# A change to a kernel

A Trainium2 kernel in raw Bass. Each change is traced through the code before it is run; then its result is given, and at the end why.

## The inputs

From the reference program:

~~~python
D_MODEL = 1024
BATCH = 1
SEQ = 256
DEPTH = 2
HEAD_DIM = 64
EPS = 1e-6
DA_HEADS = 4
DA_QK = HEAD_DIM
DA_V = 2 * HEAD_DIM
DA_WIDTH = DA_HEADS * DA_V
Q_BLOCK = 128
ROPE_THETA = 500000.0
ROT_DIM = HEAD_DIM // 4
SC_WIDTH = 256
SC_GROUPS = 4
CONV_W = 3
GLA_HEADS = 4
GLA_DK = 32
GLA_DV = 64
GLA_KW = GLA_HEADS * GLA_DK
GLA_VW = GLA_HEADS * GLA_DV
GLA_GATE_RANK = 16
GLA_GATE_TEMP = 16.0
GLA_CHUNK = 64
MIX_WIDTH = DA_WIDTH + SC_WIDTH + GLA_VW
IN_SIZES = (DA_HEADS * 2 * DA_QK, DA_HEADS * 2 * DA_QK, DA_WIDTH,
            SC_WIDTH, SC_WIDTH, SC_WIDTH,
            GLA_KW, GLA_KW, GLA_VW, GLA_VW, GLA_GATE_RANK)
IN_WIDTH = 3088
PEER_HEADS = 8
PEER_NKEYS = 128
PEER_EXPERTS = PEER_NKEYS * PEER_NKEYS
PEER_HALF = 128
PEER_QDIM = 2 * PEER_HALF
PEER_TOPK = 16
PEER_TOKEN_BLOCK = 128
N_MIXERS = 2
N_ATTN_LAYERS = (DEPTH + 1) // 2
N_RET_LAYERS = DEPTH // 2
NORM_EPS = 1e-6
N_NORMS = 6
D_FF = 2816
DILATED_GROUPS = ((128, 1), (512, 4), (2048, 16))
H_A = 16
def setup_inputs(seed=0):
    out = dict(first_inputs(seed))
    for name, value in second_inputs(seed + 1).items():
        if name != "x":
            out[name + "_2"] = value
    return out
def setup_inputs(seed=0):
    import zlib
    import numpy as np
    out = dict(_drawn_inputs(seed))
    spreads = {}
    factors = {'gla_norm': 3.687, 'norm_ffn': 3.923}
    for name, (base, spread) in spreads.items():
        noise = np.random.default_rng([zlib.crc32(name.encode()), seed]).standard_normal(out[name].shape)
        drawn = base * np.exp(spread * noise) if base else spread * noise
        out[name] = __import__('jax').numpy.asarray(drawn.astype(out[name].dtype))
    for name, factor in factors.items():
        out[name] = (out[name] * factor).astype(out[name].dtype)
    return out
~~~

## The kernel

This version passes the check below. Parts that the changes do not touch are left out, as marked.

~~~python
import concourse.bass as bass
from concourse import mybir
from concourse.alu_op_type import AluOpType as ALU
from contextlib import ExitStack, contextmanager
import math
import numpy as np
f32 = mybir.dt.float32
u32 = mybir.dt.uint32
i32 = mybir.dt.int32
ACT = mybir.ActivationFunctionType
AX = mybir.AxisListType.X
P = 128
SEQ = 256
NT = SEQ // P
D = 1024
KD = D // P
# ... lines 17 to 49 left out
SLOT = KD * CH
C_ID, C_MASK, C_SEL, C_BD, C_IOTA, C_INV = 0, 128, 384, 388, 644, 660
C_N = 668
R_COS, R_SIN, R_RELF, R_MF, R_RELB, R_MB = 0, 256, 512, 1024, 1536, 2048
R_N = 2560
TOEPW = 576
ROWW = NG * TOEPW
RES = 4
STEPS = SEQ // RES
NBLOCK = 13
WINDOW = 12
PAIRS = AH // 2
COUPLES = PAIRS * NT
KEYS = 2 * SEQ
def constants():
    c = np.zeros((P, C_N), np.float32)
    c[:, C_ID:C_ID + P] = np.eye(P)
    q, k = np.arange(P)[:, None], np.arange(P)[None]
    c[:, C_MASK + P:C_MASK + 2 * P] = np.where(k <= q, 0.0, NEG)
    c[:, C_SEL:C_SEL + GH] = (q // GDK == np.arange(GH)[None]) * np.float32(GDK ** -0.5)
    c[:, C_BD:C_BD + SEQ] = (q // GDK == np.arange(GH * GDV)[None] // GDV)
    c[:, C_IOTA:C_IOTA + TOPK] = np.arange(TOPK)
    c[:, C_INV:C_INV + ROT] = np.float32(500000.0) ** (-np.arange(0, 2 * ROT, 2, dtype=np.float32) / np.float32(2 * ROT))
    r = np.zeros((P, R_N), np.float32)
    inv = (1.0 / (10000.0 ** np.linspace(0.0, 1.0, P, dtype=np.float32))).astype(np.float32)
    ang = inv[:, None] * np.arange(SEQ, dtype=np.float32)[None]
    r[:, R_COS:R_COS + SEQ] = np.cos(ang)
    r[:, R_SIN:R_SIN + SEQ] = np.sin(ang)
    for jt in range(NT):
        rel = np.arange(SEQ)[None] - (jt * P + np.arange(P)[:, None])
        s = slice(jt * SEQ, (jt + 1) * SEQ)
        r[:, R_RELF:R_MF][:, s] = np.maximum(rel, 0)
        r[:, R_MF:R_RELB][:, s] = rel >= 0
        r[:, R_RELB:R_MB][:, s] = np.maximum(-rel, 0)
        r[:, R_MB:R_N][:, s] = rel <= 0
    oh = np.zeros((NBUCKET + 1, ROWW), np.float32)
    groups = [0] * 7 + [1] * 3 + [2] * 3
    ahead = [3 - n for n in range(7)] + 2 * [1 - n for n in range(3)]
    for n in range(NBLOCK):
        dil = DIL[groups[n]]
        rel = RES * (STEPS - 1 - np.arange(2 * STEPS - 1)) + ahead[n]
        half, exact = NBUCKET // 2, NBUCKET // 4
        m = np.abs(rel)
        large = exact + (np.log(np.maximum(m, 1) / exact) / np.log(1024 / exact) * (half - exact)).astype(np.int64)
        large = np.minimum(large, half - 1)
        b = (rel > 0) * half + np.where(m < exact, m, large)
        b = np.where((rel % dil == 0) & (m <= RADIUS * dil), b, NBUCKET)
        oh[b, n * P + np.arange(2 * STEPS - 1)] = 1.0
    return {"tables": c, "ret_tables": r, "bucket_onehot": oh}
class Tally:
    def __init__(self, n=0):
        self.n, self.turns = n, []
    def at(self):
        v = self.n
        for reg, per in self.turns:
            v = reg * per + v
        return v
    def add(self, k=1):
        self.n += k
        return self.at()
    def one(self):
        self.n += 1
        return 1
@contextmanager
def turns(eng, trips, counted):
    with eng.Fori(0, trips) as i:
        before = {t: t.n for t in counted}
        for t, per in counted.items():
            t.turns.append((i, per))
        yield i
        for t, per in counted.items():
            assert t.n - before[t] == per, (t.n - before[t], per)
            t.turns.pop()
            t.n = before[t] + trips * per
PLAN = [("final", 0), ("swiglu", 0), ("dilated", 0), ("swiglu", 1), ("swiglu", 2), ("retention", 0), ("swiglu", 3)]
STAGES = DEPTH * NT
BANKED = 26
PICKS = PH * TOPK
SHARED = STAGES * PICKS - TOPK
LAG_V, LAG_DIAG, LAG_SUM = 18, 19, 21
# ... lines 130 to 138 stand in the diff
    "kdn": 42, "prod0": 42, "rope": 46, "prod1": 48, "lam": 50, "sc0": 63, "states": 64, "sc1": 66, "sm0": 67,
    "intra": 69, "sc2": 72, "inter": 74, "sm1": 75, "sc3": 80, "gstats": 82, "convz": 83, "sm2": 84, "conv": 86,
    "sm3": 89, "stats": 95, "stats2": 96, "o0a": 101, "o1a": 104, "sum2": 104, "normed2": 107, "hT2": 109,
    "tokens": 19, "final": 20, "pre": 24, "early": 28, "mul0": 50, "mul1": 61, "mul2": 74, "mul3": 87}
ACT_AT = {
    "hT": 26, "gate": 33, "p4b": 34, "exps": 36, "trg": 37, "p0b": 40, "decay0": 40, "decay1": 43, "kdn": 46,
    "p1b": 47, "trq": 56, "p5b": 58, "trk": 59, "lam": 60, "sc0": 66, "wts": 66, "sc1": 69, "av0": 71, "p2b": 73,
    "sc2": 75, "pv0": 76, "av1": 79, "p3b": 81, "sc3": 83, "pv1": 84, "trG": 85, "trc": 87, "av2": 88, "pv2": 89,
    "av3": 93, "pv3": 96, "stats": 96, "trO": 100, "hT2": 111, "q0b": 117, "qt0": 118, "qs0": 122, "q1b": 123,
    "qt1": 128, "q2b": 129, "qs1": 131, "qt2": 134, "q3b": 136, "qs2": 137, "qt3": 138, "qs3": 140,
    "tokens": 20, "columns": 35, "silu0": 48, "silu1": 59, "turn0": 63, "silu2": 72, "turn1": 76, "silu3": 85, "turn2": 88, "turn3": 96}
PE_AT = {
    "hT": 26, "tail": 28, "p4a": 30, "gate": 32, "p4b": 32, "trg": 36, "p0a": 37, "p0b": 39, "p1a": 42, "kdn": 46,
    "p1b": 46, "c0": 49, "p5a": 53, "trq": 56, "p5b": 57, "trk": 59, "c1": 60, "sc0": 65, "states": 65, "p2a": 66,
    "sc1": 68, "intra": 69, "av0": 71, "p2b": 72, "sc2": 74, "inter": 75, "pv0": 75, "p3a": 76, "av1": 79, "p3b": 80,
    "sc3": 82, "pv1": 83, "trG": 86, "trc": 87, "av2": 88, "pv2": 89, "o0b": 90, "av3": 93, "o1b": 93, "pv3": 96,
    "trO": 100, "o0a": 102, "o1a": 105, "hT2": 111, "q0a": 113, "q0b": 116, "qt0": 118, "q1a": 119, "qs0": 122,
    "q1b": 122, "q2a": 125, "qt1": 127, "q2b": 128, "qs1": 131, "q3a": 131, "qt2": 134, "q3b": 135, "qs2": 137,
    "qt3": 138, "qs3": 140,
    "columns": 33, "gate0a": 40, "gate0b": 45, "gate1a": 51, "gate1b": 56, "turn0": 61, "gate2a": 64, "gate2b": 69, "turn1": 74,
    "gate3a": 77, "gate3b": 82, "turn2": 87, "turn3": 94}
POOL_AT = {
    "sum": 26, "diff0": 41, "diff1": 44, "inter": 80, "stats": 100, "sum2": 111,
    "final": 22, "pre": 26}
BASE = [-PE_AT["qs0"] - 2, -6] + [PICKS * (i - 1) for i in range(2, STAGES + 1)]
FOR_ACT = ["hT0", "hT1", "p4", "gT", "p0", "kdT", "p1", "qT", "p5", "kT", "a0", "p2", "o0", "a1", "p3", "o1", "ogT", "cT",
           "a2", "o2", "a3", "o3", "oT", "xT0", "xT1", "q0", "t0", "s0", "q1", "t1", "q2", "s1", "t2", "q3", "s2", "t3", "s3"]
OPENING = ["hT0", "hT1", "p4", "gT", "p0", "p1", "qT", "kT", "p2", "kdT", "a0", "o0", "a1", "p5", "o1", "a2", "a3", "o2", "o3",
           "p3", "oT", "cT", "ogT", "xT0", "xT1", "q0", "t0", "s0", "q0b", "t0b", "s0b", "q1", "t1", "q2", "s1", "t2", "q3",
           "s2", "t3", "s3"]
OPENING_BANKS = (4, 2, 6, 3)
OPENING_ORDER = (4, 0, 1, 2, 5, 3)
def act_ring_bank(n):
    return OPENING_BANKS[n % len(OPENING_BANKS)] if n < len(OPENING) else 4 + 2 * (n % 2)
def map_bank(i, h):
    return 7 if i == 0 and h % 2 else 2 * (i % NT)
class Strewn:
    def __init__(self, stage, early, at):
        self.slots = (BASE[i] + at[name] for i in range(STAGES + 1) for name in (stage(i) if i < STAGES else early()))
        self.at = next(self.slots)
    def upto(self, slot):
        while self.at is not None and self.at <= slot:
            self.at = next(self.slots, None)
def program(nc, a, out, scratch, plan):
    ctx = ExitStack()
    with ctx:
        def sb(name, shape, dt=f32):
            return ctx.enter_context(nc.sbuf_tensor(name, shape, dt))
        def sem(name):
            return ctx.enter_context(nc.semaphore(name))
        x = sb("x", [P, NT, D])
        xn = sb("xn", [P, NT, D])
        hT = sb("hT", [P, KD, SEQ])
        grow = sb("grow", [P, 2, D])
        tab = sb("tab", [P, C_N])
        ident = tab[:, C_ID:C_ID + P]
        mask2 = tab[:, C_MASK:C_MASK + SEQ]
        ones = sb("ones", [P, CHUNK])
        mhalf = sb("mhalf", [P, 16])
        st = sb("st", [P, 64])
        junk = sb("junk", [P, D])
        ARENA = 42528
        arena = sb("arena", [P, ARENA])
        pos = [0]
        def part(*shape, at=None):
            if at is not None:
                pos[0] = at
            n = math.prod(shape)
            v = arena[:, pos[0]:pos[0] + n]
            pos[0] += n
            assert pos[0] <= ARENA, pos
            if len(shape) == 1:
                return v
            names = "abcde"[:len(shape)]
            return v.rearrange(f"p ({' '.join(names)}) -> p {' '.join(names)}", **dict(zip(names, shape)))
        w = part(2, SLOT, at=0)
        wh = part(NHALF, HALF, at=0)
        wd = part(3, 2, D)
        M = part(SUB_BLOCKS, SUB, SUB, at=2 * SLOT)
        assert pos[0] == 2 * SLOT + 4 * D
        def mixer_parts(flat):
            maps = flat[:, 0:4 * SEQ].rearrange("p (a m s) -> p a m s", a=2, m=2)
            heads = flat[:, 5 * SEQ:7 * SEQ].rearrange("p (h n) -> p h n", h=QH)
            return maps, flat[:, 4 * SEQ:5 * SEQ], heads, flat[:, 7 * SEQ:8 * SEQ].rearrange("p (h e) -> p h e", h=GH)
        later_parts = mixer_parts(arena[:, 2 * SLOT:2 * SLOT + 8 * SEQ])
        common = pos[0]
        lamrow = part(DEPTH, 4, QK)
        gainrow = part(DEPTH, P)
        glarow = part(DEPTH, GDV)
        convw = part(DEPTH, 2, 3)
        gatew = part(DEPTH, P)
        gateb = part(DEPTH)
        keyn = part(DEPTH, 2, P)
        wtail = part(DEPTH, KD, RANK)
        keyT = part(2, P)
        trig = part(6, NT, ROT)
        posf = part(NT)
        posi = part(NT).bitcast(i32)
        kint = part(NT, ROT).bitcast(i32)
        lrT = part(P)
        urow = part(RING, D)
        vrow = part(RING_V, D)
        bias_rows = vrow[:, 0:2, :].rearrange("p a n -> p (a n)")
# ... lines 242 to 248 stand in the diff
        rif = part(2, TOPK)
        cand = part(TOPK, TOPK)
        cand2 = part(TOPK * TOPK)
        csc = part(4, TOPK)
        caf = part(2, TOPK)
        oh = part(2, TOPK, TOPK)
        ef = part(2, TOPK)
        eidf = part(TOPK)
        hdot = part(4, TOPK)
        gel = part(4, TOPK)
        gex = part(4, TOPK)
        wgt = part(4, TOPK)
        rsm = part(4, 4)
        ri = part(2, TOPK).bitcast(u32)
        ci = part(TOPK).bitcast(u32)
        cab = part(2, TOPK).bitcast(u32)
        eid = part(4, TOPK).bitcast(u32)
        natural = pos[0]
        proj = part(5 * CH)
        vk = part(NT, CH)
        gT = part(2, P)
        qT = part(2, QH, P)
        kT = part(QH, SEQ)
        bT = part(2, P)
        zc = part(2, P + 2)
        stt = part(NCH, SEQ)
        kept_place.append(part(HALF))
        sgr = part(GH, GDV)
        zg, lg, cb, eb, qb, kd = (part(P) for _ in range(6))
        qsel = part(P, GH)
        atT = part(GH, CHUNK)
        kdn = part(P)
        rt = proj[:, 2 * CH:2 * CH + 4 * 16 * ROT].rearrange("p (a b e) -> p a b e", a=4, b=16)
        extra = part(EARLY - 2, SLOT, at=natural)
        hiddenT = part(EARLY, 2, SEQ)
        gated = part(2, FP)
        aN = part(2, SEQ, at=natural)
        aT = part(SEQ)
        cy = part(P)
        qn = part(CH, at=natural + 2 * CH)
        pq = part(4, P)
        hflat = hT[:, :, :].rearrange("p k s -> p (k s)")
        h1 = hflat[:, 0:KD * P].rearrange("p (k s) -> p k s", k=KD)
        diag = hflat[:, KD * P:KD * P + DIAGS * P].rearrange("p (d q) -> p d q", d=DIAGS)
        mid = junk[:, P:2 * P].rearrange("p (a c i) -> p a c i", a=2, c=2)
        qmid = junk[:, CH:CH + SUB * 2 * GH].rearrange("p (i h) -> p i h", h=GH)
        ptmp = part(2, CH, at=common)
        second = pos[0]
        ffh = part(2, 2, SEQ, at=second + D)
        products = part(4, KD // 2, 2, P)
        rowsums = part(4, KD // 2, P)
        tokens = part(2, 2 * NT, 2 * P)
        copies = part(2, 2, 2, 2 * P)
        shared = part(2 * P)
        hidden_sums = part(2, P)
        wd_rest = part(NPIECE - 3, 2, D)
        qk2 = part(2, 3 * KD, SEQ, at=second)
        qT2, kT2 = qk2[:, 0], qk2[:, 1]
        v2 = part(NT, NG * D)
        bias = part(4, WINDOW * STEPS)
        ssc = part(2, KEYS)
        pT2 = part(2, KEYS)
        oT = part(KD, SEQ)
        side_cols = part(4 * 3 * KD // 2 * ADH)
        four_cols = part(4, 2, KD // 2, P, at=SLOT + 5 * KD * P)
        assert pos[0] == second
        own_shared = part(2 * P, at=ARENA - 2 * P)
        wqk = arena[:, SLOT:SLOT + 2 * KD * P].rearrange("p (m k n) -> p m k n", m=2, k=KD)
        wv = arena[:, SLOT + 2 * KD * P:SLOT + 5 * KD * P].rearrange("p (g k n) -> p g k n", g=NG, k=KD)
        rtab = part(R_N, at=second)
        rq = part(KD, SEQ)
        rk = part(KD, SEQ)
        rvals = part(2, NT, CH)
        rgates = part(2, 2, NT, CH)
        dlg = part(8, 2 * RH)
        bns = part(4, 6)
        mv = part(4, 2)
        dec = part(RH, 4, SEQ)
        rp = part(2, 4, SEQ)
        rotating = pos[0]
# ... lines 329 to 335 left out
        part_cols = part(4, KD // 2, 2 * P, at=2 * SLOT)
# ... lines 337 to 373 left out
        h_ready = [sem(f"weight_half_ready_{s}") for s in range(NHALF)]
        h_free = [sem(f"weight_half_free_{s}") for s in range(NHALF)]
        kept_ready_w = [sem(f"kept_weights_ready_{n}") for n in range(len(KEPT))]
        kept_free = [sem(f"kept_weights_free_{n}") for n in range(len(KEPT))]
# ... lines 378 to 444 left out
        assert 2 * NHALF + len(params[1]) < 24
# ... lines 446 to 460 left out
        def downs_of(j):
            return wd[:, j] if j < 3 else wd_rest[:, j - 3]
# ... lines 463 to 479 left out
        third_place = {"dilated": arena[:, SLOT + 5 * KD * P:2 * SLOT + 5 * KD * P], "retention": arena[:, 2 * SLOT:3 * SLOT]}
# ... lines 481 to 492 left out
        def _(pe):
# ... lines 494 to 632 left out
            def half_chunk(o, part, first=0, between=None, kept=None):
                if kept is None:
                    n = halves.n
                    halves.add(1)
                    s = n % NHALF
                    pe.wait_ge(h_ready[s], 16 * (n // NHALF + 1))
                    wk = wh[:, s, :].rearrange("p (k n) -> p k n", n=CH)
                    after = h_free[s]
                else:
                    n, L, last = kept
                    pe.wait_ge(kept_ready_w[n], 16 * (L + 1))
                    wk = kept_place[n].rearrange("p (k n) -> p k n", n=CH)
# ... lines 645 to 679 left out
            def stage(i):
# ... lines 681 to 683 left out
                def kept_half(matrix, c, part):
                    piece = (matrix, c, part)
                    return (KEPT.index(piece), L, t == NT - 1) if piece in KEPT else None
# ... lines 687 to 752 left out
                def opening():
# ... lines 754 to 873 left out
                    pair = [(s0 + part) % NHALF for part in range(2)]
# ... lines 875 to 898 left out
                    for part in range(2):
                        n = s0 + part
                        pe.wait_ge(h_ready[n % NHALF], 16 * (n // NHALF + 1))
# ... lines 902 to 1163 left out
            def swiglu():
# ... lines 1165 to 1214 left out
                def down_of(j, ts, src):
                    for t in ts:
                        for m in range(2):
                            for half in range(2):
                                ins = nc.tensor.matmul(pb[:, 2 * t + half, :], src[:, m, t * P:(t + 1) * P],
                                                       wd[:, j % 3, m, half * CH:(half + 1) * CH],
# ... lines 1221 to 1349 left out
            def dilated():
# ... lines 1351 to 1440 left out
                def weighted(v):
# ... lines 1442 to 1448 left out
                    for j, (g, kt) in enumerate(((0, 0), (0, 1), (1, t), (2, t))):
                        for i in range(2):
                            h = 2 * pair + i
                            ins = nc.tensor.matmul(pb[i * ADH:(i + 1) * ADH, 2 + pair % 2, t * P:(t + 1) * P],
                                                   v2[:, kt, g * D + h * ADH:g * D + (h + 1) * ADH],
# ... lines 1454 to 1591 left out
        def _(dve):
# ... lines 1593 to 1607 left out
            def norm(dst=None, signal=True):
# ... lines 1609 to 1616 left out
                V.tensor_scalar(st[:, 2:4], st[:, 0:2], 1.0 / D, EPS, ALU.mult, ALU.add).then_inc(dve_pool, 1)
# ... lines 1618 to 1635 left out
            def post_norm(factor, last=False, ahead=None, stage_of=None):
# ... lines 1637 to 1645 left out
                for t in range(NT):
# ... lines 1647 to 1649 left out
                    elif t == 0:
# ... lines 1651 to 1653 left out
                        summed(1, 1, xn[:, 1, CH:D], pb[:, 3, :])
# ... lines 1655 to 1657 left out
                        summed(1, 1, xn[:, 1, CH:D], spare)
                        scaled(xn[:, 1, CH:D], 1, 1)
                        dve.wait_ge(pe_dve, tile_sums[0])
                        summed(0, 1, spare, pb[:, 2, :])
                        scaled(xn[:, 0, CH:D], 0, 1)
# ... lines 1663 to 1669 left out
                    V.tensor_scalar(st[:, 2 + t:3 + t], st[:, 12 + t:13 + t], 1.0 / D, EPS, ALU.mult, ALU.add).then_inc(dve_pool, 1)
# ... lines 1671 to 1686 left out
                    V.tensor_scalar(st[:, 6 + t:7 + t], st[:, t:t + 1], 1.0 / D, EPS, ALU.mult, ALU.add).then_inc(dve_pool, 1)
# ... lines 1688 to 1721 left out
            def stage(i):
# ... lines 1723 to 1732 left out
                def square(gain):
# ... lines 1734 to 1736 left out
                    V.tensor_scalar(st[:, 2:3], st[:, 0:1], 1.0 / D, EPS, ALU.mult, ALU.add).then_inc(dve_pool, 1)
# ... lines 1738 to 1920 left out
                def opening():
# ... lines 1922 to 1966 left out
                    V.tensor_scalar(st[:, 59:60], st[:, 58:59], 1.0 / D, EPS, ALU.mult, ALU.add).then_inc(dve_pool, 1)
# ... lines 1968 to 2115 left out
            def dot(n):
# ... lines 2117 to 2121 left out
                V.tensor_tensor_reduce(out=row, in0=row, in1=xn[:, n // PICKS % NT, :] if n < first else pflat[:, 0:D],
# ... lines 2123 to 2134 left out
            def square_of(t):
# ... lines 2136 to 2138 left out
                V.tensor_scalar(st[:, 2 + t:3 + t], st[:, t:t + 1], 1.0 / D, EPS, ALU.mult, ALU.add).then_inc(dve_pool, 1)
# ... lines 2140 to 2167 left out
            def first_block():
# ... lines 2169 to 2192 left out
                for n in range(SHARED, STAGES * PICKS):
# ... lines 2194 to 2196 left out
                    V.scalar_tensor_tensor(out=x[:, NT - 1, CH:D], in0=vrow[:, n % RING_V, CH:D],
                                           scalar=wgt[:, (heads - 1) % 4, n % TOPK:n % TOPK + 1], in1=x[:, NT - 1, CH:D],
# ... lines 2199 to 2714 left out
        def _(act):
# ... lines 2716 to 2733 left out
            rest = [junk[:, 0:CH], junk[:, CH:D], ptmp[:, 0, :], ptmp[:, 1, :]]
# ... lines 2735 to 3069 left out
            def swiglu(last=False):
# ... lines 3071 to 3153 left out
                A.activation(xn[:, 1, CH:D], pb[:, 2, :], ACT.Copy).then_inc(down_copied, 1)
# ... lines 3155 to 3459 left out
        def _(sp):
# ... lines 3461 to 3470 left out
            def chunk(mat, col, row=0):
                v = mat[row:row + D, :].rearrange("(k p) n -> p k n", p=P)
# ... lines 3473 to 3477 left out
            def half(mat, c, part, piece, i):
                src = mat[part * (D // 2):(part + 1) * (D // 2), c * CH:(c + 1) * CH].rearrange("(k p) n -> p k n", p=P)
                if piece in KEPT:
                    k = KEPT.index(piece)
# ... lines 3482 to 3485 left out
                    sp.dma_start(kept_place[k].rearrange("p (k n) -> p k n", n=CH), src).then_inc(kept_ready_w[k], 16)
                    return
                n, s = halves[0], halves[0] % NHALF
                halves[0] += 1
                if n >= NHALF:
                    sp.wait_ge(h_free[s], n // NHALF)
# ... lines 3492 to 3496 left out
            def first_block():
                for i in range(STAGES):
# ... lines 3499 to 3503 left out
                    for n, piece in enumerate(pieces):
                        half(mats[piece[0]], piece[1], piece[2], piece, i)
                        if i == 0 and n == NHALF - 1:
                            small(params[0], par2_ready)
                            sp.dma_start(x[:, 1, :], a["x"][0, P:2 * P, :]).then_inc(x_ready[1], 16)
                        if i == 0 and 2 * NHALF < n <= 2 * NHALF + len(params[1]):
                            small(params[1][n - 2 * NHALF - 1:n - 2 * NHALF], par3_ready)
                for s in range(NHALF):
                    sp.wait_ge(h_free[s], (halves[0] - s + NHALF - 1) // NHALF)
                for k in range(len(KEPT)):
                    sp.wait_ge(kept_free[k], DEPTH)
            def swiglu(l, s):
# ... lines 3516 to 3521 left out
                def down(j):
# ... lines 3523 to 3527 left out
                    sp.dma_start(wd[:, j % 3, :, :], wdn[:, j, :, :]).then_inc(wd_ready[j % 3], 16)
# ... lines 3529 to 3579 left out
            def retention():
                cols = [2 * D, D, D + CH, 0, CH]
                cols += [2 * D + d * RV + h * CH for h in range(RH) for d in range(3)][1:]
# ... lines 3583 to 3587 left out
                fill_third(third_place["retention"], a["ret_w_out_2"][0], CH, D)
                fill(chunk(a["ret_w_out_2"][0], 0, D))
# ... lines 3590 to 3613 left out
def kernel(**inputs):
# ... lines 3615 to 3622 left out
    out = nc.dram_tensor("out", (1, SEQ, D), f32, kind="ExternalOutput").ap()
# ... lines 3624 to 3626 left out
~~~

## The check

Each version is built for the chip and then run in the instruction-level simulator with its race detector on. The run must end, and the outputs must be finite and agree with the reference within bounds. A version can fail by a data race, a semaphore race, a deadlock, NaN or inf, wrong values, a read of memory that it has not written, or a refusal by the build. The simulator fills memory that was never written with NaN and refuses most reads of bytes that still belong to an earlier tile.

## Change 1, to the kernel above

~~~diff
--- before.py
+++ after.py
@@ -130,9 +130,9 @@
 def route_at(u):
     return 6 if u % PH == 0 else 2
 HALF = KD // 2 * CH
-NHALF = 4
+NHALF = 3
 IN_ORDER = (4, 0, 1, 5, 2, 3)
-KEPT = (("q", 3, 1),)
+KEPT = (("q", 3, 1), ("q", 3, 0),)
 SUB_BLOCKS = CHUNK * NT // SUB
 DVE_AT = {
     "xupd": 18, "sum": 20, "normed": 22, "tail": 27, "gate": 30, "scan": 33, "diff0": 34, "diff1": 37, "glaq": 40,
@@ -242,7 +242,7 @@
         onehot = vrow[:, 2:4, :].rearrange("p a n -> p (a n)")
         buckets = urow[:, 2, 0:NG * AH]
         opening_parts = mixer_parts(urow[:, 0:2, :].rearrange("p a n -> p (a n)"))
-        kept_place = []
+        kept_place = [arena[:, NHALF * HALF:2 * SLOT]]
         score = part(PH, 2, NKEY)
         rs2 = part(2, NKEY)
         rv = part(2, TOPK)
~~~

### Trace

1. Hunk 1: `NHALF` goes from 4 to 3, and it sizes `wh`, `h_ready`, `h_free`, the `% NHALF` indices and the points where `first_block` issues small DMAs. `KEPT` gains `("q", 3, 0)`, which adds one `kept_ready_w` and one `kept_free`. Hunk 2: `kept_place` starts with `arena[:, NHALF * HALF:2 * SLOT]`, and the later `kept_place.append(part(HALF))` becomes entry 1.

2. Sizes. `SLOT` = 8·512 = 4096 floats and `HALF` = 4·512 = 2048. The new place is arena 6144..8192, exactly 2048 floats, so `rearrange("p (k n) -> p k n", n=CH)` gives k = 4, matching the source of `half`. `KEPT` has two pieces and `kept_place` two entries. The append still takes one `HALF`, so the parts after it do not move. Space is unchanged there.

3. Semaphores. Two fewer ring semaphores and two more kept ones leave the total equal. `assert 2 * NHALF + len(params[1]) < 24` only gets looser.

4. Ring counts. PE waits `h_ready[s]` for `16 * (n // NHALF + 1)`. Trip n=0 gives slot 0, 16; n=2 gives slot 2, 16; n=3 gives slot 0, 32. SP waits `h_free[s]` ≥ n // 3, so n=3 waits for 1 on slot 0. Both sides skip pieces in `KEPT`, SP by its `return`, PE by its `kept` branch. At the end with N loads, slot s has had (N - s + 2) // 3 of them, which is the drain expression. The counts agree.

5. Could the two-half path break with three slots? `pair = [(s0 + part) % NHALF for part in range(2)]` gives (2, 0) when s0 % 3 = 2. The ready wait next to it is taken per half with `n % NHALF`, so it survives the wrap. Whether lines 875 to 898 read the two slots as adjacent is left out. This stays open and carries no weight.

6. Is the second kept piece guarded? PE waits `kept_ready_w[n]` for `16 * (L + 1)`: 16 for L=0 and 32 for L=1. SP drains `kept_free[k]` to `DEPTH` = 2 for both k. The wait before the second load is in left-out lines 3482 to 3485. Within the projection ring, 6144..8192 is outside the shrunken `wh` (0..6144), so the ring does not hit entry 0.

7. Who else depends on where `wh` ends? The allocation lines are contiguous: `w = part(2, SLOT, at=0)`, `wh = part(NHALF, HALF, at=0)`, `wd = part(3, 2, D)`. `wd` has no `at=`, so it starts at the cursor `wh` leaves. Before, that was 4·2048 = 8192, making `wd` 8192..14336, which ends exactly where `ffh` starts: `common` 12288, `second` 13312, plus `D` is 14336. Now the cursor is 6144. `wd` becomes 6144..12288, with slots at 6144..8192, 8192..10240 and 10240..12288.

8. Does the assert catch it? `M = part(SUB_BLOCKS, SUB, SUB, at=2 * SLOT)` resets the cursor to 8192, so `assert pos[0] == 2 * SLOT + 4 * D` still yields 12288. The build goes through, with `wd[:, 0]` lying on the upper half of `w[:, 1]` (4096..8192).

9. Is the alias live? In `swiglu`, SP issues `sp.dma_start(wd[:, j % 3, :, :], wdn[:, j, :, :]).then_inc(wd_ready[j % 3], 16)`. For j=0, 3, 6 it writes 6144..8192. The PE reads `wd[:, j % 3, m, ...]` in `down_of`. The two-slot `w`, with `extra = part(EARLY - 2, SLOT, ...)` as its early extension, is the weight-chunk buffer for the same phase; its fill lines are left out. Slot 0 is used at j=0, j=3 and later, alongside chunks that alternate through `w[:, 1]`.

10. Can a wait order them? Down pieces are tracked by `wd_ready[j % 3]`, a counter of their own. No printed wait ties a `wd` load to release of `w[:, 1]`. SP issue order does not help: the Trainium skill's DMA page says two DMAs through one engine are not ordered, and only the full completion count shows that data landed. So the `wd[:, 0]` load can overlap a `w[:, 1]` load, or the PE matmuls reading that chunk.

11. Does the kept piece meet `wd[:, 0]` too? The drain on `kept_free[k]` for `DEPTH` precedes the end of `first_block`, so a down load issued after it is ordered there. That pair closes.

12. Weighing: the ring and kept arithmetic hold, and the build assert is blind to the shift. The strongest fault is `wd` sliding 2048 floats down onto live `w[:, 1]`. Overwritten weights would also give finite wrong values, but the race detector should meet the unordered accesses first. The remaining doubt is in the unseen fill lines. The forecast is a data race in the first `swiglu`.

Verdict before the run: it fails with a data race (chance of passing: 10 in 100).

### Result

The version failed with a data race.

~~~text
RaceCondition: Single-core race (core 0)
WRITE(arena) without proper synchronization with prior op WRITE(arena) that updates weights_ready_1 to 32, but this WRITE only waited on weights_ready_1 >= 0. Both are SDMA packets (numbered per (queue, engine) ring, over the whole run, in the order their producers registered them): prior is packets on HWDGE queue of SP (qSPDynamicHW) engines 0,1,2,3,4,5,6,7,8,9,10,11,12,13,14,15 (#121 on engine 0); current is packets on HWDGE queue of SP (qSPDynamicHW) engines 0,1,2,3,4,5,6,7,8,9,10,11,12,13,14,15 (#126 on engine 0): same ring (engine 0), but no packet from #121 up to (not including) #126 car [cut]
Prior Instruction I-23139 :  SP DMACopy out=[dt.float32@arena_set+6144:[[42528, 128], [256, 8], [1, 256]]] in=[dt.float32@in_ffn_w_up_2_set+256:[[2816, 128], [360448, 8], [1, 256]]] queue=qSPDynamicHW mode=Copy oob_is_err=True cce_op=AluOpType.bypass single_packet=False ant_dge_precooked=True  update:S[weights_ready_1]+=16
Current Instruction I-23145 :  SP DMACopy out=[dt.float32@arena_set+6144:[[42528, 128], [1024, 2], [1, 1024]]] in=[dt.float32@in_ffn_w_down_2_set:[[1024, 128], [131072, 2], [1, 1024]]] queue=qSPDynamicHW mode=Copy oob_is_err=True cce_op=AluOpType.bypass single_packet=False ant_dge_precooked=True  update:S[down_weights_ready_0]+=16
~~~

## Trying a fix

Steps 7 to 10 found this. The current write is `wd[:, 0]` at arena 6144..8192, updating down_weights_ready_0. The prior is an up-weight load to the same floats, updating weights_ready_1 to 32; the current one waited on >= 0. `NHALF = 3` moved the cursor.

~~~diff
--- before.py
+++ after.py
@@ -214,5 +214,5 @@
         w = part(2, SLOT, at=0)
         wh = part(NHALF, HALF, at=0)
-        wd = part(3, 2, D)
+        wd = part(3, 2, D, at=2 * SLOT)
         M = part(SUB_BLOCKS, SUB, SUB, at=2 * SLOT)
         assert pos[0] == 2 * SLOT + 4 * D
~~~

Anchored at `2 * SLOT`, `wd` again fills 8192..14336, clear of `w` and ending where `ffh` starts. The other printed places carry their own `at=`, and no space total moves. The reported write comes after the projection stages, so their ring of three and both kept halves probably ran without a race. Wrong values there, or a clash between the kept place and a left-out early user of 6144..8192, remain possible, but weigh little. Chance of passing: 90 in 100.

The patched version passed the check.

The run confirms that with `wd` at 8192 the reported pair no longer clashes, and that the ring of three and both kept halves pass the checker; the patched version was not run on a chip. The patch cures the fault and gives up nothing of the change. "The other printed places carry their own `at=`" is false: `lamrow = part(DEPTH, 4, QK)` has none and follows `M`'s reset. That the write follows the projections rests on left-out call order.

## Why change 1 failed

The rule that decides the case is in the Trainium skill's DMA page: sharing a queue or ring does not order two DMAs' writes; a wait on the earlier one's completion semaphore, made by the issuing engine before it issues the later one, does. Before the change no such wait was needed for this pair: four halves of `wh` ended exactly at `2 * SLOT`, so `wd` and `w` were disjoint.

A chip could be harmed: either write may land last, and even in order the down piece replaces up weights that the PE may still need (not run).

The trace in hindsight. The forecast was right, by the right cause. Steps 7 and 8 decided it and hold: the recomputed start of `wd`, and the assert that is blind to it. Steps 9 and 10 rested on left-out fill and down lines for the use of `w[:, 1]` and for missing waits; the message confirms both for this pair, up chunk against down piece. Step 11 also assumed that the down loads are issued after the `first_block` drain; the call order is not printed. The unseen refill wait of step 6 is settled for the checker by the patched version, which keeps `NHALF = 3` and both kept pieces.

To carry over. When a count that sizes one overlaid buffer changes, recompute the start of every later buffer that inherits the cursor, and check whether a later `at=` hides the slide from the size assert.
